# Reordering the tail of the layer-1 expert loop: weight-chunk order, TensorE order and VectorE order for the last two experts

A Trainium2 kernel in raw Bass, reviewed for correctness before it was run.

## The reference

~~~python
import jax, jax.numpy as jnp
from jax import lax
import numpy as np
D_MODEL = 1024
BATCH = 1
SEQ = 512
DEPTH = 2
GRID_W = 64
CTX_LEN = 256
N_MIXERS = 2
N_A_LAYERS = (DEPTH + N_MIXERS - 1) // N_MIXERS
N_B_LAYERS = DEPTH // N_MIXERS
D_RNN = D_MODEL
CONV_W = 4
LRU_BLOCKS = 8
LRU_BLOCK = D_RNN // LRU_BLOCKS
LRU_C = 8.0
MLA_HEADS = 16
QK_NOPE = 64
QK_ROPE = 32
QK_DIM = QK_NOPE + QK_ROPE
V_DIM = 64
Q_LORA = 384
KV_LORA = 256
ROPE_FREQS = QK_ROPE // 4
ROPE_BASE = 10000.0
Q_BLOCK = 128
ATTN_SCALE = QK_DIM ** -0.5
N_EXPERTS = 16
D_EXPERT = 1024
CAPACITY_FACTOR = 2
EPS = 1e-6
kernel_name = "hybrid_rglru_mla_ecmoe_dit"
def rmsnorm(x, g):
    xf = x.astype(jnp.float32)
    y = xf * lax.rsqrt(jnp.mean(xf * xf, axis=-1, keepdims=True) + EPS)
    return (y * g.astype(jnp.float32)).astype(x.dtype)
def adaln(cvec, w, b):
    m = jax.nn.silu(cvec) @ w + b
    return jnp.split(m[..., None, :], 6, axis=-1)
def modulate(h, shift, scale):
    return h * (1 + scale) + shift
def axial_rope(rows):
    row = jnp.broadcast_to(jnp.arange(rows)[:, None], (rows, GRID_W)).reshape(-1)
    col = jnp.broadcast_to(jnp.arange(GRID_W)[None, :], (rows, GRID_W)).reshape(-1)
    pos = jnp.stack([row, col], axis=-1).astype(jnp.float32)
    freq = ROPE_BASE ** (-jnp.arange(ROPE_FREQS, dtype=jnp.float32) / ROPE_FREQS)
    ang = pos[:, :, None] * freq
    return jnp.cos(ang), jnp.sin(ang)
def apply_rope(x, cos, sin):
    xr = x.reshape(x.shape[:-1] + (2, 2, ROPE_FREQS))
    x1 = xr[..., 0, :]
    x2 = xr[..., 1, :]
    out = jnp.stack([x1 * cos - x2 * sin, x1 * sin + x2 * cos], axis=-2)
    return out.reshape(x.shape).astype(x.dtype)
def dwconv_centred(x, w, b):
    T = x.shape[1]
    xp = jnp.pad(x, ((0, 0), (CONV_W // 2, CONV_W - 1 - CONV_W // 2), (0, 0)))
    y = xp[:, 0:T] * w[0]
    for k in range(1, CONV_W):
        y = y + xp[:, k:k + T] * w[k]
    return y + b
def rglru_direction(xc, w_g, b_g, lam, h0, reverse):
    B, T, _ = xc.shape
    xb = xc.reshape(B, T, LRU_BLOCKS, LRU_BLOCK)
    g = jnp.einsum('btnk,gnkj->gbtnj', xb, w_g).reshape(2, B, T, D_RNN) + b_g[:, None, None, :]
    r = jax.nn.sigmoid(g[0].astype(jnp.float32))
    ig = jax.nn.sigmoid(g[1].astype(jnp.float32))
    log_a = -LRU_C * r * jax.nn.softplus(-lam.astype(jnp.float32))
    a = jnp.exp(log_a)
    u = jnp.sqrt(-jnp.expm1(2.0 * log_a)) * (ig * xc.astype(jnp.float32))
    def step(h, au):
        at, ut = au
        h = at * h + ut
        return h, h
    h_last, hs = lax.scan(step, h0, (jnp.moveaxis(a, 1, 0), jnp.moveaxis(u, 1, 0)), reverse=reverse)
    return jnp.moveaxis(hs, 0, 1), h_last
def rglru_mixer(h_lat, h_ctx, w_in, conv_w, conv_b, gate_w, gate_b, lam, w_out, need_ctx):
    def branches(h):
        z = h @ w_in
        return jax.nn.gelu(z[..., :D_RNN]), dwconv_centred(z[..., D_RNN:], conv_w, conv_b)
    B = h_lat.shape[0]
    g_ctx, xc_ctx = branches(h_ctx)
    g_lat, xc_lat = branches(h_lat)
    y_lat = 0.0
    y_ctx = 0.0
    for d in range(2):
        h0 = jnp.zeros((B, D_RNN), jnp.float32)
        yc, hc = rglru_direction(xc_ctx, gate_w[d], gate_b[d], lam[d], h0, reverse=(d == 1))
        yl, _ = rglru_direction(xc_lat, gate_w[d], gate_b[d], lam[d], hc, reverse=(d == 1))
        y_lat = y_lat + yl
        y_ctx = y_ctx + yc
    out_lat = (y_lat.astype(h_lat.dtype) * g_lat) @ w_out
    out_ctx = (y_ctx.astype(h_ctx.dtype) * g_ctx) @ w_out if need_ctx else None
    return out_lat, out_ctx
def mla_qkv(h, w_in, q_norm, kv_norm, w_uq, w_ukv, cos, sin):
    B, L, _ = h.shape
    z = h @ w_in
    cq = z[..., :Q_LORA]
    ckv = z[..., Q_LORA:Q_LORA + KV_LORA]
    kr = z[..., Q_LORA + KV_LORA:]
    q = (rmsnorm(cq, q_norm) @ w_uq).reshape(B, L, MLA_HEADS, QK_DIM)
    kv = (rmsnorm(ckv, kv_norm) @ w_ukv).reshape(B, L, MLA_HEADS, QK_NOPE + V_DIM)
    q_nope, q_rope = q[..., :QK_NOPE], q[..., QK_NOPE:]
    k_nope, v = kv[..., :QK_NOPE], kv[..., QK_NOPE:]
    if cos is not None:
        q_rope = apply_rope(q_rope, cos[:, None], sin[:, None])
        kr = apply_rope(kr, cos, sin)
    k_rope = jnp.broadcast_to(kr[:, :, None, :], (B, L, MLA_HEADS, QK_ROPE))
    return (jnp.concatenate([q_nope, q_rope], axis=-1),
            jnp.concatenate([k_nope, k_rope], axis=-1), v)
def attend(q, k, v):
    s = jnp.einsum('bqhd,bkhd->bhqk', q, k).astype(jnp.float32) * ATTN_SCALE
    p = jax.nn.softmax(s, axis=-1).astype(v.dtype)
    return jnp.einsum('bhqk,bkhd->bqhd', p, v)
def mla_mixer(h_lat, h_ctx, w_in, q_norm, kv_norm, w_uq, w_ukv, w_o, cos, sin, need_ctx):
    B, T, _ = h_lat.shape
    q_lat, k_lat, v_lat = mla_qkv(h_lat, w_in, q_norm, kv_norm, w_uq, w_ukv, cos, sin)
    q_ctx, k_ctx, v_ctx = mla_qkv(h_ctx, w_in, q_norm, kv_norm, w_uq, w_ukv, None, None)
    k_all = jnp.concatenate([k_lat, k_ctx], axis=1)
    v_all = jnp.concatenate([v_lat, v_ctx], axis=1)
    nb = T // Q_BLOCK
    qb = q_lat.reshape(B, nb, Q_BLOCK, MLA_HEADS, QK_DIM).swapaxes(0, 1)
    o = lax.map(lambda qq: attend(qq, k_all, v_all), qb)
    out_lat = o.swapaxes(0, 1).reshape(B, T, MLA_HEADS * V_DIM) @ w_o
    out_ctx = None
    if need_ctx:
        Lc = h_ctx.shape[1]
        out_ctx = attend(q_ctx, k_ctx, v_ctx).reshape(B, Lc, MLA_HEADS * V_DIM) @ w_o
    return out_lat, out_ctx
def ec_moe(h, router, w_up, w_down):
    B, T, _ = h.shape
    cap = CAPACITY_FACTOR * T // N_EXPERTS
    aff = jax.nn.softmax((h @ router).astype(jnp.float32), axis=-1)
    gate, idx = lax.top_k(jnp.swapaxes(aff, 1, 2), cap)
    bidx = jnp.arange(B)[:, None, None]
    xg = h[bidx, idx]
    up = jnp.einsum('becd,edf->becf', xg, w_up)
    hid = jax.nn.silu(up[..., :D_EXPERT]) * up[..., D_EXPERT:]
    y = jnp.einsum('becf,efd->becd', hid, w_down) * gate[..., None].astype(h.dtype)
    return jnp.zeros_like(h).at[bidx, idx].add(y)
def setup_inputs(seed: int = 0) -> dict:
    key = jax.random.key(seed)
    ks = jax.random.split(key, 32)
    f32 = jnp.float32
    nrm = lambda k, shape, s: jax.random.normal(k, shape, f32) * s
    a0 = jax.random.uniform(ks[12], (N_A_LAYERS, 2, D_RNN), f32, 0.9, 0.999)
    return {
        "x": nrm(ks[0], (BATCH, SEQ, D_MODEL), 1.0),
        "c": nrm(ks[1], (BATCH, D_MODEL), 1.0),
        "ctx": nrm(ks[2], (BATCH, CTX_LEN, D_MODEL), 1.0),
        "c_ctx": nrm(ks[3], (D_MODEL,), 1.0),
        "ada_w": nrm(ks[4], (DEPTH, D_MODEL, 6 * D_MODEL), 0.5 * D_MODEL ** -0.5),
        "ada_b": nrm(ks[5], (DEPTH, 6 * D_MODEL), 0.01),
        "norm_mix": 1.0 + nrm(ks[6], (DEPTH, D_MODEL), 0.01),
        "norm_ffn": 1.0 + nrm(ks[7], (DEPTH, D_MODEL), 0.01),
        "norm_final": 1.0 + nrm(ks[8], (D_MODEL,), 0.01),
        "lru_w_in": nrm(ks[9], (N_A_LAYERS, D_MODEL, 2 * D_RNN), D_MODEL ** -0.5),
        "lru_conv_w": nrm(ks[10], (N_A_LAYERS, CONV_W, D_RNN), CONV_W ** -0.5),
        "lru_conv_b": nrm(ks[11], (N_A_LAYERS, D_RNN), 0.01),
        "lru_gate_w": nrm(ks[13], (N_A_LAYERS, 2, 2, LRU_BLOCKS, LRU_BLOCK, LRU_BLOCK), LRU_BLOCK ** -0.5),
        "lru_gate_b": nrm(ks[14], (N_A_LAYERS, 2, 2, D_RNN), 0.01),
        "lru_lambda": jnp.log(a0) - jnp.log1p(-a0),
        "lru_w_out": nrm(ks[15], (N_A_LAYERS, D_RNN, D_MODEL), D_RNN ** -0.5),
        "mla_w_in": nrm(ks[16], (N_B_LAYERS, D_MODEL, Q_LORA + KV_LORA + QK_ROPE), D_MODEL ** -0.5),
        "mla_q_norm": 1.0 + nrm(ks[17], (N_B_LAYERS, Q_LORA), 0.01),
        "mla_kv_norm": 1.0 + nrm(ks[18], (N_B_LAYERS, KV_LORA), 0.01),
        "mla_w_uq": nrm(ks[19], (N_B_LAYERS, Q_LORA, MLA_HEADS * QK_DIM), Q_LORA ** -0.5),
        "mla_w_ukv": nrm(ks[20], (N_B_LAYERS, KV_LORA, MLA_HEADS * (QK_NOPE + V_DIM)), KV_LORA ** -0.5),
        "mla_w_o": nrm(ks[21], (N_B_LAYERS, MLA_HEADS * V_DIM, D_MODEL), (MLA_HEADS * V_DIM) ** -0.5),
        "moe_router": nrm(ks[22], (DEPTH, D_MODEL, N_EXPERTS), D_MODEL ** -0.5),
        "moe_w_up": nrm(ks[23], (DEPTH, N_EXPERTS, D_MODEL, 2 * D_EXPERT), D_MODEL ** -0.5),
        "moe_w_down": nrm(ks[24], (DEPTH, N_EXPERTS, D_EXPERT, D_MODEL), D_EXPERT ** -0.5),
    }
def reference(x, c, ctx, c_ctx, ada_w, ada_b, norm_mix, norm_ffn, norm_final,
              lru_w_in, lru_conv_w, lru_conv_b, lru_gate_w, lru_gate_b, lru_lambda, lru_w_out,
              mla_w_in, mla_q_norm, mla_kv_norm, mla_w_uq, mla_w_ukv, mla_w_o,
              moe_router, moe_w_up, moe_w_down):
    T = x.shape[1]
    ROWS = T // GRID_W
    cos, sin = axial_rope(ROWS)
    for i in range(DEPTH):
        need_ctx = i < DEPTH - 1
        s1, sc1, g1, s2, sc2, g2 = adaln(c, ada_w[i], ada_b[i])
        s1c, sc1c, g1c, s2c, sc2c, g2c = adaln(c_ctx, ada_w[i], ada_b[i])
        h_lat = modulate(rmsnorm(x, norm_mix[i]), s1, sc1)
        h_ctx = modulate(rmsnorm(ctx, norm_mix[i]), s1c, sc1c)
        j = i // N_MIXERS
        if i % N_MIXERS == 0:
            o_lat, o_ctx = rglru_mixer(h_lat, h_ctx, lru_w_in[j], lru_conv_w[j], lru_conv_b[j],
                                       lru_gate_w[j], lru_gate_b[j], lru_lambda[j], lru_w_out[j], need_ctx)
        else:
            o_lat, o_ctx = mla_mixer(h_lat, h_ctx, mla_w_in[j], mla_q_norm[j], mla_kv_norm[j],
                                     mla_w_uq[j], mla_w_ukv[j], mla_w_o[j], cos, sin, need_ctx)
        x = x + g1 * o_lat
        x = x + g2 * ec_moe(modulate(rmsnorm(x, norm_ffn[i]), s2, sc2),
                            moe_router[i], moe_w_up[i], moe_w_down[i])
        if need_ctx:
            ctx = ctx + g1c * o_ctx
            ctx = ctx + g2c * ec_moe(modulate(rmsnorm(ctx, norm_ffn[i]), s2c, sc2c),
                                     moe_router[i], moe_w_up[i], moe_w_down[i])
    return rmsnorm(x, norm_final)
_drawn_inputs = setup_inputs
def setup_inputs(seed=0):
    import zlib
    import numpy as np
    out = dict(_drawn_inputs(seed))
    spreads = {}
    factors = {'ctx': 2.748,
     'ada_b': 3.467,
     'norm_mix': 8.0,
     'norm_ffn': 8.0,
     'norm_final': 36.629,
     'lru_conv_b': 5.348,
     'lru_gate_b': 8.0,
     'mla_q_norm': 22.359,
     'mla_kv_norm': 24.216}
    for name, (base, spread) in spreads.items():
        noise = np.random.default_rng([zlib.crc32(name.encode()), seed]).standard_normal(out[name].shape)
        drawn = base * np.exp(spread * noise) if base else spread * noise
        out[name] = __import__('jax').numpy.asarray(drawn.astype(out[name].dtype))
    for name, factor in factors.items():
        out[name] = (out[name] * factor).astype(out[name].dtype)
    return out
~~~

## The kernel before

This version passed the check below.

Parts that the change does not touch are left out, as marked.

~~~python
from contextlib import ExitStack
import numpy as np
import concourse.bass as bass
from concourse import mybir
ALU = mybir.AluOpType
ACT = mybir.ActivationFunctionType
F32 = mybir.dt.float32
F32R = mybir.dt.float32r
U32 = mybir.dt.uint32
AX_X = mybir.AxisListType.X
P = 128
RING = 8
BANK = 512
EPS = 1e-6
LRU_C = 8.0
GRID_W = 64
ROPE_BASE = 10000.0
class Chain:
    def __init__(self, eng, sem):
        self.eng, self.sem, self.n = eng, sem, 0
    def step(self, ins):
        self.n = self.n + 1
        ins.then_inc(self.sem, 1)
        self.eng.wait_ge(self.sem, self.n)
def build(nc, x, c, ctx, c_ctx, ada_w, ada_b, norm_mix, norm_ffn, norm_final, lru_w_in, lru_conv_w, lru_conv_b,
          lru_gate_w, lru_gate_b, lru_lambda, lru_w_out, mla_w_in, mla_q_norm, mla_kv_norm, mla_w_uq, mla_w_ukv,
          mla_w_o, moe_router, moe_w_up, moe_w_down, rope, out):
    TL, D = x.shape[1], x.shape[2]
    TC = ctx.shape[1]
    T = TL + TC
    KD = D // P
    TLT, TT = TL // P, T // P
    L, E = moe_router.shape[0], moe_router.shape[2]
    F = moe_w_down.shape[2]
    CAPL, CAPC = 2 * TL // E, 2 * TC // E
    CAP = [CAPL + CAPC, CAPL]
    FFT = [TT, TLT]
    QL, KVL = mla_q_norm.shape[1], mla_kv_norm.shape[1]
    ROPE = mla_w_in.shape[2] - QL - KVL
    H = 16
    NOPE = mla_w_uq.shape[2] // H - ROPE
    QK = NOPE + ROPE
    VD = mla_w_ukv.shape[2] // H - NOPE
    HG = 4
    NG = H // HG
    LAG = 3
    KQ, KKV = QL // P, KVL // P
    FQ = ROPE // 4
    SCALE = float(QK) ** -0.5
    CONV = lru_conv_w.shape[1]
    MODW = 2 * D
    MZ = QL + KVL + ROPE
    MLA_K = [(0, 3), (3, 6), (6, 8)]
    assert (D, TL, TC, T, F) == (1024, 512, 256, 768, 1024) and CAPL % 8 == 0 and CAPC % 8 == 0 and CONV == 4
    mods = nc.dram_tensor("mods", [L, 2, 6 * D], F32).ap()
    stream = nc.dram_tensor("stream", [T, D], F32).ap()
    normed = nc.dram_tensor("normed", [T, D], F32).ap()
    NCH = 21
    EARLY = (14, 15, 16, 17, 18, 19, 20)
    chunks, slot_loads, slot_turns = [], [0] * NCH, [0] * NCH
    place = {}
    def chunk(name, slot):
        place[name] = (slot, slot_loads[slot] + 1, slot_turns[slot] + 1)
        chunks.append((name, slot, slot_turns[slot]))
        slot_loads[slot] += 1
        slot_turns[slot] += 1
    def opened(slots):
        for slot in slots:
            slot_turns[slot] += 1
    blocks = [("u", 0), ("u", 1)]
    for n in range(KD):
        blocks.append(("g", n))
        if n + 2 < KD:
            blocks.append(("u", n + 2))
    at_block = {b: p for p, b in enumerate(blocks)}
    def in_name(p):
        kind, n = blocks[p]
        return ("lru_in", n // 2 + (KD // 2 if kind == "u" else 0))
    SIDE = [(1, 0, 4), (1, 4, 8), (2, 0, 3), (2, 3, 6), (2, 6, 8), (3, 0, 3), (3, 3, 6), (3, 6, 8)]
    plan = [("in", 0), ("in", 1)]
    for n in range(KD):
        g, k0, k1 = SIDE[n]
        beside = [("ada", g, k) for k in range(k0, k1)]
        if n == 0:
            plan += beside + [("gate", n, 0), ("gate", n, 1)]
        elif n < KD - 1:
            plan += [("gate", n, 0)] + beside[0:3] + [("gate", n, 1)] + beside[3:]
        else:
            plan += [("gate", n, 0), ("gate", n, 1)] + beside
        plan.append(("in", at_block["g", n]))
        if k1 == KD:
            plan.append(("turn", g))
        if n + 2 < KD:
            plan.append(("in", at_block["u", n + 2]))
    def plan_chunk(item):
        return {"in": lambda: in_name(item[1]), "gate": lambda: ("gate", item[2]), "ada": lambda: item, "turn": lambda: None}[item[0]]()
    last_use = {plan_chunk(item): i for i, item in enumerate(plan)}
    free_at = [k - KD for k in range(RING)]
    for k in range(KD):
        chunk(("ada", 0, k), k)
    for i, item in enumerate(plan):
        name = plan_chunk(item)
        if name is not None and name not in place:
            slot = min(range(RING), key=lambda q: free_at[q])
            assert free_at[slot] < i
            chunk(name, slot)
            free_at[slot] = last_use[name]
    for j in range(4):
        slot = min(range(RING), key=lambda q: free_at[q])
        chunk(("lru_out", j), slot)
        free_at[slot] = len(plan) + j
    Y_SLOT = min(range(RING), key=lambda q: free_at[q])
    opened([Y_SLOT])
    free_at[Y_SLOT] = len(plan) + 4 + KD
    for k in range(KD):
        slot = min([q for q in range(RING) if q != Y_SLOT], key=lambda q: free_at[q])
        chunk(("ada", 4, k), slot)
        free_at[slot] = len(plan) + 4 + k
    def expert_order(lay):
        up = [[("up", lay, e, k) for k in range(KD)] for e in range(E)]
        down = [[("down", lay, e, c) for c in range(4)] for e in range(E)]
        order = up[0] + up[1]
        for e in range(E - 2):
            order += down[e] + up[e + 2]
        return order + down[E - 2] + down[E - 1]
    now = len(plan) + 100
    opened(range(RING, NCH))
    free_at += [now] * (NCH - RING)
    def queue(names, slots):
        nonlocal now
        for name in names:
            slot = min(slots, key=lambda q: free_at[q])
            chunk(name, slot)
            now += 1
            free_at[slot] = now
    queue(expert_order(0), range(NCH))
    queue([("ada", 5, k) for k in range(KD)], range(RING, NCH))
    for j in range(3):
        chunk(("mla_in", j), j)
    for j in range(KQ):
        chunk(("uq", j), 3 + j)
    for j in range(KKV):
        chunk(("ukv", j), 6 + j)
    for j in range(4):
        chunk(("w_o", j), j)
    opened(EARLY)
    WO_SLOTS = (4, 5)
    opened(WO_SLOTS)
    for slot in range(NCH):
        free_at[slot] = now + (2 if slot < 4 or slot in WO_SLOTS else 0 if slot < RING else 1 if slot in EARLY else 3)
    now += 4
    queue(expert_order(1), range(NCH))
    with ExitStack() as es:
        def sb(name, shape, dt=F32, st=es):
            return st.enter_context(nc.sbuf_tensor("sb_" + name, shape, dt))
        def sem(name):
            return es.enter_context(nc.semaphore(name))
        wide = es.enter_context(nc.psum_tensor("wide", [P, 4, BANK], F32))
        duo = es.enter_context(nc.psum_tensor("duo", [P, 2, BANK], F32))
        turned = es.enter_context(nc.psum_tensor("turned", [P, 2, BANK], F32))
        def phase(*tensors):
            st = ExitStack()
            made = [sb(n, s, d, st) for n, s, d in tensors]
            return st, made
        st, (ring_r,) = phase(("ring_r", [P, RING, 2048], F32R))
        st.close()
        ring = sb("ring", [P, RING, 2048])
        ident = sb("ident", [P, P])
        eps = sb("eps", [P, 1])
        pA = sb("pA", [P, 48])
        pB = sb("pB", [P, 96])
        modc = [sb("modc0", [P, 96]), sb("modc1", [P, 96])]
        cols = sb("cols", [P, 14, KD])
        st, (hidT1,) = phase(("hidT1", [P, 4, P], F32))
        st.close()
        router = sb("router", [P, L, KD, 2 * E])
        logit_parts = sb("logit_parts", [P, P])
        logits = sb("logits", [P, TT, E])
        stat = sb("stat", [P, 3, TT])
        lam = sb("lam", [P, 8, 16])
        idx_t = sb("idx_t", [P, E], U32)
        gate_t = sb("gate_t", [P, E])
        mx = sb("mx", [P, 4, TT])
        marks = sb("marks", [P, 64])
        aff = sb("aff", [P, TT, E])
        aff2 = sb("aff2", [P, 2, 3 * E])
        st, (rowsA, rowsB) = phase(("rowsA", [P, P], F32), ("rowsB", [P, P], F32))
        st.close()
        st, (k_wlo0,) = phase(("k_wlo0", [P, HG * NOPE], F32R))
        st.close()
        affT = sb("affT", [3 * E, 2 * P])
        top_i = sb("top_i", [3 * E, CAPL], U32)
        first = sb("first", [3 * E, 1])
        st, (k_wlo1,) = phase(("k_wlo1", [P, HG * NOPE], F32R))
        st.close()
        lists = sb("lists", [3 * E, 4, CAPL])
        merged = sb("merged", [CAPL, 4, 3 * E])
        ahead = sb("ahead", [CAPL, 2, E])
        pair_u = sb("pair_u", [P, E // 2], U32)
        pair_idx = sb("pair_idx", [P, E // 2])
# ... lines 201 to 264 left out
        LAST = [(0, 1), (1, 1), (0, 0), (1, 0), (2, 1), (3, 1), (2, 0), (3, 0)]
# ... lines 266 to 311 left out
        NCONST = 16
# ... lines 313 to 318 left out
        B_CONV, B_CB, B_GB, B_LAM = 0, CONV * KD, CONV * KD + KD, CONV * KD + KD + 4 * KD
        B_QN = B_LAM + 2 * KD
        B_KVN = B_QN + KQ
        NB = B_KVN + KKV
        N_COL = [[0, 1], [2, 3], [4, 5], [6, None]]
# ... lines 324 to 332 left out
        Y = areaY
        RT, XT, IT = units[:, 0:3, :], units[:, 3:6, :], units[:, 6:9, :]
        SQ, XC = units[:, 9:11, :], units[:, 11:13, :]
# ... lines 336 to 361 left out
        EARLY_K = [KD - 1, KD - 2]
# ... lines 363 to 417 left out
        def _(sp):
# ... lines 419 to 427 left out
            def load(name, slot, before):
# ... lines 429 to 450 left out
                elif name[0] == "ukv":
                    src = mla_w_ukv[0, name[1] * P:(name[1] + 1) * P, :]
                elif name[0] == "up":
                    src = moe_w_up[name[1], name[2], name[3] * P:(name[3] + 1) * P, :]
                elif name[0] == "down":
                    src = moe_w_down[name[1]].rearrange("e (c p r) n -> e c p (r n)", p=P, r=2)[name[2], name[3]]
                sp.dma_start(dst, src).then_inc(landed[slot], 16)
# ... lines 458 to 479 left out
            for name, slot, before in chunks:
                if name == ("up", 0, 0, 4):
                    sp.wait_ge(s_gath, 16)
                if name == ("down", 1, 0, 3):
                    sp.wait_ge(s_gath, 16 * E + 16)
                if name == ("uq", 0):
# ... lines 486 to 488 left out
                if name[0] == "ada" and name[2] == KD - 1:
                    load_bias(name[1])
                if name[0] in ("up", "down") and name[1] == 1 and slot in direct:
                    direct.remove(slot)
                    left_slot(slot)
# ... lines 494 to 505 left out
        def _(pe):
            mm = nc.tensor.matmul
            def arrived(name):
                slot, n, _ = place[name]
                pe.wait_ge(landed[slot], 16 * n)
            def turn(dst, src, plain=False):
                n = src.shape[0]
                if plain:
# ... lines 514 to 627 left out
            def out_project(lay, s, names):
                n_t = FFT[lay]
                pe.wait_ge(s_router, 16 * L)
                def first_two():
                    lhs, w = [out_lhs(lay, t) for t in range(2)], [out_w(lay, k) for k in range(KD)]
                    for k in range(KD):
# ... lines 634 to 636 left out
                        for t in range(2):
                            for n in range(2):
                                mm(wide[:, 2 * t + n, :], lhs[t][1][:, k, :], w[k][1][:, n * BANK:(n + 1) * BANK], start=k == 0, stop=False)
                    for t in range(2):
                        pe.wait_ge(s_hlo, L0[lay] + t + 1)
                        for k in range(KD):
                            for n in range(2):
                                mm(wide[:, 2 * t + n, :], lhs[t][2][:, k, :], w[k][1][:, n * BANK:(n + 1) * BANK], start=False, stop=False)
                    for t in range(2):
                        for k in range(KD):
                            if t == 0:
                                pe.wait_ge(s_wlo, W0[lay] + k + 1)
                            for n in range(2):
                                ins = mm(wide[:, 2 * t + n, :], lhs[t][1][:, k, :], w[k][2][:, n * BANK:(n + 1) * BANK],
                                         start=False, stop=k == KD - 1)
                        ins.then_inc(s_o[lay], 1)
                def product(t, k0, k1):
# ... lines 654 to 748 left out
            def experts(lay):
                M = CAP[lay]
                done = lay * E
                MT = M if lay == 0 else P
# ... lines 753 to 760 left out
                def add_rows(p, t, halves=(0, 1)):
                    if t == 0 and halves[0] == 0:
                        pe.wait_ge(s_ylo, p + 1)
                    for n in halves:
# ... lines 765 to 767 left out
                        half = slice(n * BANK, (n + 1) * BANK)
                        mm(wide[:, 2 + n, :], pick[:, t * P:(t + 1) * P], ye_hi[:, half], start=True, stop=False)
                        mm(wide[:, 2 + n, :], pick[:, t * P:(t + 1) * P], ye_lo[:, half], start=False, stop=True).then_inc(s_acc, 1)
                def up(e, first):
                    pe.wait_ge(s_xgT, (done + (e if lay == 0 else e // 2)) * 2 + 2)
                    if not first:
                        pe.wait_ge(s_hid, done + e)
                    mine = xT[:, :, 0:CAPL] if lay == 0 else xT1[:, :, e % 2 * CAPL:(e % 2 + 1) * CAPL]
                    for group in range(0, KD, KD):
                        for k in range(group, group + KD):
                            arrived(("up", lay, e, k))
                            w = ring_at(("up", lay, e, k))
                            for s in range(2):
                                for n in range(2):
                                    at = (2 * s + n) * BANK
                                    ins = mm(wide[n * CAPL:(n + 1) * CAPL, s, :], mine[:, k, :], w[:, at:at + BANK],
                                             start=k == 0, stop=k == KD - 1)
                            if lay == 1:
                                ins.then_inc(used[place["up", lay, e, k][0]], 1)
                            if lay == 1 and e == E - 1 and k >= 2:
                                for j in ((k - 2,) if k < 6 else (2 * k - 8, 2 * k - 7)):
                                    add_rows(E // 2 - 2, j // 2, (j % 2,))
                        if lay == 0:
                            for k in range(group, group + KD):
                                w = ring_at(("up", lay, e, k))
                                for n in range(4):
                                    ins = mm(wide[n * CAPC:(n + 1) * CAPC, 2, :], xT[:, k, CAPL:M], w[:, n * BANK:(n + 1) * BANK],
                                             start=k == 0, stop=k == KD - 1)
                                ins.then_inc(used[place["up", lay, e, k][0]], 1)
                def turn_hid(e, parts):
                    banks = duo if lay == 0 and e == 0 else turned
                    pe.wait_ge(s_hid, done + e + 1)
                    if banks is turned:
                        pe.wait_ge(s_xgT, 2 * done + parts)
                    if lay == 0:
                        for kk in range(4):
                            at = 2 * P * (kk // 2) + kk % 2
                            turn(banks[:, 1, kk * P:(kk + 1) * P], hid_c[:, at:at + 2 * P - 1:2])
                    for kk in range(4):
                        at = 2 * P * (kk // 2) + kk % 2
                        ins = turn(banks[:, 0, kk * P:(kk + 1) * P], hidn[lay][:, at:at + 2 * P - 1:2])
                    ins.then_inc(s_hidtr, 1)
                def add_last_rows():
                    for j, (t, n) in enumerate(LAST):
                        pe.wait_ge(s_ye[1], 2 * E - n)
                        pe.wait_ge(s_added, TLT * (E - 2) + j - 1)
                        mm(wide[:, 2 + j % 2, :], pick[:, t * P:(t + 1) * P].bitcast(F32), ye1[:, n * BANK:(n + 1) * BANK],
                           start=True, stop=True).then_inc(s_acc, 1)
                def down(e):
                    lat, both = (duo[:, 0, :], duo[:, 1, :]) if e < E - 1 else (wide[:, 0, :], wide[:, 1, :])
                    pe.wait_ge(s_hidT, done + e + 1)
                    if lay == 0 and e < E - 1:
                        pe.wait_ge(s_ye[0], e + 1)
                    elif 1 <= e < E - 1:
                        pe.wait_ge(s_ye[1], 2 * e)
                    for h in range(2):
                        for c in (2 * h, 2 * h + 1):
                            arrived(("down", lay, e, c))
                            w = ring_at(("down", lay, e, c)).rearrange("p (r n) -> p r n", r=2)
                            for r in range(2):
                                for n in range(2):
                                    ins = mm(lat[n * CAPL:(n + 1) * CAPL, :], hidnT[lay][:, 2 * (c % 2) + r, h * CAPL:(h + 1) * CAPL],
                                             w[:, r, n * BANK:(n + 1) * BANK], start=c == 0 and r == 0, stop=c == 3 and r == 1)
                            if lay == 1:
                                ins.then_inc(used[place["down", lay, e, c][0]], 1)
                                if e >= 2 and e % 2 == 0 and e < E - 2:
                                    add_rows(e // 2 - 1, c)
                    if lay == 0:
                        for c in range(4):
                            w = ring_at(("down", lay, e, c)).rearrange("p (r n) -> p r n", r=2)
                            for r in range(2):
                                for n in range(2):
                                    at = (2 * r + n) * CAPC
                                    ins = mm(both[at:at + CAPC, :], hidT_c[:, 2 * (c % 2) + r, c // 2 * CAPC:(c // 2 + 1) * CAPC],
                                             w[:, r, n * BANK:(n + 1) * BANK], start=c == 0, stop=c == 3)
                            ins.then_inc(used[place["down", lay, e, c][0]], 1)
                turn_rows(0, None)
                if lay == 0:
                    pe.wait_ge(s_modcol, 5)
                idle_products(wide[:, 3, :], 9 if lay == 0 else 6)
                up(0, True)
                if lay == 0:
                    turn_rows(1, None)
                    idle_products(wide[:, 3, :], 8)
                turn_hid(0, 4 if lay == 0 else 2)
                for i in range(E - 2):
                    up(i + 1, False)
                    if lay == 0 or i % 2 == 0:
                        turn_rows(i + 2, i + 1)
                    down(i)
                    turn_hid(i + 1, i * 2 + 6 if lay == 0 else i // 2 * 2 + 4)
                up(E - 1, False)
                down(E - 2)
                turn_hid(E - 1, 2 * E if lay == 0 else E)
                down(E - 1)
                if lay == 1:
                    add_last_rows()
            pe.wait_ge(s_sig, 2 * KD)
            idle_products(duo[:, 0, :], 20)
            out_project(0, 1, [("lru_out", j) for j in range(4)])
            turn_choice(0)
            experts(0)
            for k in range(KD):
                ada_chunk(5, k)
            turn_mods(5)
            idle_products(duo[:, 0, :], 48)
            turn_tile(2, 0)
            idle_products(duo[:, 0, :], 5)
            turn_tile(2, 1)
            idle_products(duo[:, 0, :], 7)
            for step in range(TT + 1):
                if step < TT:
                    t = step
                    if t >= 2:
                        pe.wait_ge(s_cqn, t - 1)
                    else:
                        pe.wait_ge(s_ye[0], E + 1)
                        pe.wait_ge(s_modcol, 6)
                    pe.wait_ge(s_hlo, MLA_L0 + t + 1)
                    b = 2 * (t % 2)
                    _, lhs_hi, lhs_lo = mla_lhs(t)
                    for k in range(KD):
                        if t == 0:
                            pe.wait_ge(s_wlo, MLA_W0 + k + 1)
                        _, w_hi, w_lo = mla_w(k)
                        for i, (lhs, w) in enumerate(((lhs_hi, w_hi), (lhs_lo, w_hi), (lhs_hi, w_lo))):
                            edge = dict(start=k == 0 and i == 0, stop=k == KD - 1 and i == 2)
                            if t < TLT:
                                mm(wide[:, b, 0:QL], lhs[:, k, :], w[:, 0:QL], **edge)
                            ins = mm(wide[:, b + 1, 0:MZ - QL], lhs[:, k, :], w[:, QL:MZ], **edge)
                        if t == TT - 1 and k in (2, 5):
                            ins.then_inc(used[place[("mla_in", k // 3)][0]], 1)
                    ins.then_inc(s_mz, 1)
                    if step + 2 < TT:
                        turn_tile(2, step + 2)
                if step >= 1:
                    t = step - 1
                    pe.wait_ge(s_cqn, t + 1)
                    if step == TT - 2:
                        idle_products(wide[:, 2, :], 10)
                    if t >= 1:
                        pe.wait_ge(s_cqT, t)
                    for k in range(KQ if t < TLT else 0):
                        turn(duo[:, 0, k * P:(k + 1) * P], cqn[:, t % 2, k * P:(k + 1) * P])
                    for k in range(KKV):
                        ins = turn(duo[:, 1, k * P:(k + 1) * P], cqn[:, t % 2, QL + k * P:QL + (k + 1) * P])
                        if step == TT and k == 0:
                            ins.then_inc(used[place[("mla_in", 2)][0]], 1)
                    ins.then_inc(s_cqtr, 1)
            pe.wait_ge(s_krr, 7 * TLT + 1)
            for t in range(TT):
                ins = turn(wide[:, t // 4, t % 4 * P:(t % 4 + 1) * P], krope[:, t, :])
            ins.then_inc(s_krt, 1)
            pe.wait_ge(s_cqT, TT)
            for g in range(NG):
                def k_project(j):
                    pe.wait_ge(*((s_kT, g * 4 + (j + 1)) if j else (s_OT, g * 2 + 2)))
                    if j == 0:
                        pe.wait_ge(s_wlo, GW0 + GW * (g + 1))
                    pair, cols_, n = key_job(j)
                    out = duo[:, 1, 0:n]
                    for k in range(KKV):
                        w_hi = kv_hi[:, k, 0, 2 * pair:2 * pair + 2, :].rearrange("p h n -> p (h n)")
                        w_lo = (k_wlo0, k_wlo1)[k][:, 2 * pair * NOPE:(2 * pair + 2) * NOPE]
                        c_hi, c_lo = ckvT[:, k, cols_], ckv_lo[:, cols_.start // P:cols_.stop // P, k, :]
                        ins = mm(out, w_hi, c_hi, start=k == 0, stop=False)
                        if g == NG - 1 and j == TLT - 2 and k == 0:
                            ins.then_inc(used[place["uq", KQ - 1][0]], 1)
                        mm(out, w_lo, c_hi, start=False, stop=False)
                        ins = mm(out.rearrange("p (t n) -> p t n", n=P), w_hi, c_lo, start=False, stop=k == KKV - 1)
                    ins.then_inc(s_kv, 1)
                def v_project(t):
# ... lines 940 to 1028 left out
                U = HG * TLT
# ... lines 1030 to 1047 left out
        def _(act):
# ... lines 1049 to 1219 left out
            def experts(lay):
                M = CAP[lay]
                done = lay * E
                def silu(e):
                    slot, _, n = place["up", lay, e, KD - 1]
                    act.wait_ge(used[slot], n)
                    ins = fn(sig[lay][:], wide[:, 0, :], ACT.Silu)
# ... lines 1227 to 1229 left out
                def hidden(e):
# ... lines 1231 to 1234 left out
                    fn(hidnT[lay][:], banks[:, 0, :].rearrange("p (k m) -> p k m", k=4), ACT.Copy).then_inc(s_hidT, 1)
                def output_rows(e):
                    slot, _, n = place["down", lay, e, 3]
                    act.wait_ge(used[slot], n)
                    lat, both, rows_out = (duo[:, 0, :], duo[:, 1, :], ye) if e < E - 1 else (wide[:, 0, :], wide[:, 1, :], xg)
# ... lines 1240 to 1258 left out
                for i in range(E - 2):
                    silu(i + 1)
                    if lay == 0:
                        output_rows(i)
                    hidden(i + 1)
                    if lay == 1 and i % 2:
# ... lines 1265 to 1267 left out
                if lay == 0:
                    output_rows(E - 2)
                    output_rows(E - 1)
            norm_and_logits(0)
            experts(0)
# ... lines 1273 to 1406 left out
        def _(dve):
# ... lines 1408 to 1598 left out
            EARLY_R = (CAPL - CAPC) // 8
# ... lines 1600 to 1618 left out
            def choose(lay):
                M = CAP[lay]
# ... lines 1621 to 1649 left out
                    chain.step(v.tensor_tensor(pair_u[CAPL:P, :], ahead[:, 1, 1:E:2], merged[:, 2, E + 1:2 * E:2], ALU.add))
                mark(s_sel, 1)
                open_experts(lay)
                if lay == 0:
                    ada_read(4)
                    mod_columns(4)
            def experts(lay):
                M = CAP[lay]
                done = lay * E
                MT = M if lay == 0 else P
                def pair_rows(p):
                    for part in range(2) if p else (1,):
                        dve.wait_ge(s_xgtr, (E + p) * 2 + (part + 1))
                        for k in range(4 * part, 4 * part + 4):
                            ins = v.tensor_scalar(xT1[:, k, :], turned[:, part, (k % 4) * P:(k % 4 + 1) * P],
                                                  cols[:, 6, k:k + 1], cols[:, 13, k:k + 1], ALU.mult, ALU.add)
                        ins.then_inc(s_xgT, 1)
                def rows(e):
                    for part in range(2):
                        dve.wait_ge(s_xgtr, (done + e) * 2 + (part + 1))
                        k = slice(4 * part, 4 * part + 4)
                        chain.step(v.tensor_tensor(
                            xT[:, k, 0:M], turned[:, part, 0:4 * MT].rearrange("p (k m) -> p k m", k=4)[:, :, 0:M], mod_a[:, k, 0:M], ALU.mult))
                        v.tensor_tensor(xT[:, k, 0:M], xT[:, k, 0:M], mod_b[:, k, 0:M], ALU.add).then_inc(s_xgT, 1)
                def hidden(e):
                    dve.wait_ge(s_silu, done + e + 1)
                    ins = v.tensor_tensor(hidn[lay][:], wide[:, 1, :], sig[lay][:], ALU.mult)
                    if lay == 0:
                        c = slice(2 * CAPC, 4 * CAPC)
                        ins = v.tensor_tensor(hid_c[c, :], wide[c, 2, :], sg_c[c, :], ALU.mult)
                    ins.then_inc(s_hid, 1)
                def output_rows(e):
                    lat, both, rows_out = (duo[:, 0, :], duo[:, 1, :], ye) if e < E - 1 else (wide[:, 0, :], wide[:, 1, :], xg)
                    gate = gate_t[:, e:e + 1]
                    slot, _, n = place["down", lay, e, 3]
                    dve.wait_ge(used[slot], n)
                    if lay == 1:
                        own = slice(e % 2 * CAPL, (e % 2 + 1) * CAPL)
                        for n in (1, 0):
                            src, half = slice(n * CAPL, (n + 1) * CAPL), slice(n * BANK, (n + 1) * BANK)
                            v.scalar_tensor_tensor(ye1[own, half], lat[src, :], gate_t[src, e:e + 1], gffn1[src, half],
                                                   ALU.mult, ALU.mult).then_inc(s_ye[1], 1)
                        return
                    if e < E - 1:
                        dve.wait_ge(s_scat, e * 16 + 32)
                    v.scalar_tensor_tensor(rows_out[0:CAPL, 0:BANK], lat[0:CAPL, :], gate[0:CAPL], gffn[0:CAPL, 0:BANK], ALU.mult, ALU.mult)
                    dve.wait_ge(s_yhi, done + e + 1)
                    c = slice(CAPL, M)
                    chain.step(v.tensor_tensor(yc[c, 0:BANK], yc[c, 0:BANK], both[c, :], ALU.add))
                    chain.step(v.tensor_tensor(rows_out[c, BANK:D], yc[c, BANK:D], yd[c, :], ALU.add))
                    v.scalar_tensor_tensor(rows_out[c, 0:BANK], yc[c, 0:BANK], gate[c], gffn[c, 0:BANK], ALU.mult, ALU.mult)
                    v.scalar_tensor_tensor(rows_out[0:M, BANK:D], rows_out[0:M, BANK:D], gate[0:M], gffn[0:M, BANK:D],
                                           ALU.mult, ALU.mult).then_inc(s_ye[lay], 1)
                def rows_lo(p):
                    dve.wait_ge(s_yhi, E + p + 1)
                    v.tensor_tensor(ye_lo[:], ye1[:], ye_hi[:].bitcast(F32), ALU.subtract).then_inc(s_ylo, 1)
                def add_pair(p):
                    for t in range(TLT):
                        for n in range(2):
                            added(2 * (TLT * p + t) + n, t, n, 2 + n)
                    pick_rows(p + 1)
                if lay == 1:
                    pair_rows(0)
                    hidden(0)
                    dve.wait_ge(s_bcast[0], 48)
                    for i in range(E - 2):
                        if i >= 2 and i % 2 == 0:
                            rows_lo(i // 2 - 1)
                        hidden(i + 1)
                        if i % 2 == 0:
                            pair_rows(i // 2 + 1)
                        if i >= 2 and i % 2 == 0:
                            add_pair(i // 2 - 1)
                        output_rows(i)
                    rows_lo(E // 2 - 2)
                    add_pair(E // 2 - 2)
                    hidden(E - 1)
                    output_rows(E - 2)
                    output_rows(E - 1)
                    return
                rows(0)
                hidden(0)
                rows(1)
                dve.wait_ge(s_scat, 32)
                for i in range(E - 2):
                    hidden(i + 1)
                    rows(i + 2)
                    output_rows(i)
                hidden(E - 1)
                output_rows(E - 2)
                output_rows(E - 1)
            def residual_norm(lay):
                s, n = 2 * lay + 1, FFT[lay]
                out_weights_lo(lay, 0, 1)
                out_lhs_lo(lay, 0)
                out_lhs_lo(lay, 1)
                out_weights_lo(lay, *range(2, KD))
                if lay == 0:
                    mod_columns(3)
                def logits_sum(t):
                    dve.wait_ge(s_logt, LG0[lay] + t + 1)
                    v.tensor_reduce(logits[:, t, :], duo[:, 1, 0:P].rearrange("p (j e) -> p e j", j=4)[:, 0:E, :],
                                    AX_X, ALU.add).then_inc(s_logr, 1)
                if lay == 0:
                    for t in range(4):
                        residual(0, s, t)
                        out_lhs_lo(0, t + 2)
                        normed_tile(s, t)
                        if t >= 1:
                            modulate(s, t - 1)
                        if t == 3:
                            logits_sum(0)
                    modulate(s, 3)
                    logits_sum(1)
                    residual(0, s, 4)
                    logits_sum(2)
                    normed_tile(s, 4)
                    logits_sum(3)
                    dve.wait_ge(s_logr, 4)
                    shift_logits(0, TLT)
                    shares(0, TLT, 1)
                    dve.wait_ge(s_afft, 1)
                    v.tensor_copy(affT[0:2 * E], turned[0:2 * E, 0, 0:2 * P]).then_inc(s_affl, 1)
                    dve.wait_ge(s_affl, 1)
                    for r in range(EARLY_R - 1):
                        sort_round(r, slice(0, 2 * E))
                    residual(0, s, 5)
                    modulate(s, 4)
                    normed_tile(s, 5)
                    modulate(s, 5)
                    logits_sum(4)
                    sort_round(EARLY_R - 1, slice(0, 2 * E))
                    logits_sum(5)
                    dve.wait_ge(s_logr, 6)
                    return
                for step in range(n + 3):
                    if step < n:
                        residual(lay, s, step)
                        if step + 2 < n:
                            out_lhs_lo(lay, step + 2)
                        if step == n - 1:
                            modulate(s, step - 1)
                        normed_tile(s, step)
                    if 1 <= step <= n and step != n - 1:
                        modulate(s, step - 1)
                    if step >= 3:
                        logits_sum(step - 3)
                dve.wait_ge(s_logr, LG0[1] + n)
            residual_norm(0)
            choose(0)
            experts(0)
            ada_read(5)
            mod_columns(5)
# ... lines 1803 to 1874 left out
            for g in range(NG):
# ... lines 1876 to 1923 left out
                U = HG * TLT
# ... lines 1925 to 1976 left out
        def _(pool):
# ... lines 1978 to 2039 left out
            def experts(lay):
                M = CAP[lay]
# ... lines 2042 to 2106 left out
INPUTS = ["x", "c", "ctx", "c_ctx", "ada_w", "ada_b", "norm_mix", "norm_ffn", "norm_final", "lru_w_in", "lru_conv_w",
# ... lines 2108 to 2114 left out
def kernel(**inputs):
    import concourse.bacc as bacc
    from concourse.bass_utils import run_bass_kernel_spmd
    nc = bacc.Bacc("TRN2", target_bir_lowering=False, num_devices=1, dynamic_dma_scratch_size=2048)
    arrays = {name: np.ascontiguousarray(inputs[name]) for name in INPUTS}
    arrays["rope"] = rope_table(inputs["x"].shape[1], 8)
    args = [nc.dram_tensor(name, a.shape, mybir.dt.from_np(a.dtype), kind="ExternalInput").ap() for name, a in arrays.items()]
    out = nc.dram_tensor("out", inputs["x"].shape, F32, kind="ExternalOutput").ap()
# ... lines 2123 to 2126 left out
~~~

## The change

In layer 1 the second-to-last expert's down projection now runs before the last expert's up projection. TensorE therefore has work that is ready while the pair-6 rows are being split for the scatter-add that rides inside `up(E - 1)`. The weight stream in `expert_order` follows the same new order. VectorE evacuates expert E-2 right after `rows_lo`, ahead of the pair's residual adds. Layer 0 keeps its old order.

~~~diff
--- before.py
+++ after.py
@@ -119,11 +119,15 @@
     def expert_order(lay):
         up = [[("up", lay, e, k) for k in range(KD)] for e in range(E)]
         down = [[("down", lay, e, c) for c in range(4)] for e in range(E)]
         order = up[0] + up[1]
-        for e in range(E - 2):
+        for e in range(E - 2 - lay):
             order += down[e] + up[e + 2]
-        return order + down[E - 2] + down[E - 1]
+        if lay:
+            order += down[E - 3] + down[E - 2] + up[E - 1]
+        else:
+            order += down[E - 2]
+        return order + down[E - 1]
     now = len(plan) + 100
     opened(range(RING, NCH))
     free_at += [now] * (NCH - RING)
     def queue(names, slots):
@@ -855,10 +859,14 @@
                     if lay == 0 or i % 2 == 0:
                         turn_rows(i + 2, i + 1)
                     down(i)
                     turn_hid(i + 1, i * 2 + 6 if lay == 0 else i // 2 * 2 + 4)
-                up(E - 1, False)
-                down(E - 2)
+                if lay == 0:
+                    up(E - 1, False)
+                    down(E - 2)
+                else:
+                    down(E - 2)
+                    up(E - 1, False)
                 turn_hid(E - 1, 2 * E if lay == 0 else E)
                 down(E - 1)
                 if lay == 1:
                     add_last_rows()
@@ -1721,11 +1729,11 @@
                         if i >= 2 and i % 2 == 0:
                             add_pair(i // 2 - 1)
                         output_rows(i)
                     rows_lo(E // 2 - 2)
+                    output_rows(E - 2)
                     add_pair(E // 2 - 2)
                     hidden(E - 1)
-                    output_rows(E - 2)
                     output_rows(E - 1)
                     return
                 rows(0)
                 hidden(0)
~~~

## The check

The check is the build for the chip, then a run in the instruction-level simulator with its race detector on. The run must end, and the outputs must be finite and agree with the reference within bounds. The ways it can end:

A. it passes
B. a data race: two accesses to the same memory (SBUF, PSUM or DRAM) that nothing orders, a PSUM bank conflict among them
C. a semaphore race: a wait that different increments can meet, or an increment or clear that is not ordered with a wait and can change what the wait sees
D. deadlock or hang: instructions wait on each other for ever, whether the build finds the cycle, the simulator stops, or the run times out
E. NaN or inf turns up in an output or on the way
F. wrong values: finite, but they differ from the reference by more than the check allows
G. a read of memory that was never written or still holds another tile's data, or an access out of bounds
H. the build refuses the kernel: no space, an operand or instruction that the hardware rules do not allow, or a check of the builder such as low-precision accumulation
I. the chip stops the program with an error

## The review, before the run

Numbers used: E=16, CAPL=64, TLT=4, and `done`=16 in layer 1.

**Weight stream against consumption.** For `lay=1`, `range(E - 2 - lay)` gives e=0..12, so the list ends ..., down12, up14, down13, down14, up15, down15. TensorE runs up14, down13 (i=13), then down14, up15, down15. The two agree. For `lay=0` the list still ends down13, up15, down14, down15, as before. Every chunk appears once and the total is unchanged. `queue` hands out slots by position, so `place` gives consistent load and turn numbers. A slot's previous occupant is always consumed earlier by TensorE, so the in-order loader cannot stall on a later chunk.

**Deadlock at the tail.**
- `down(14)` waits for `s_hidT` >= 31, which is ScalarE `hidden(14)` after `turn_hid(14)`. It also waits for `s_ye[1]` >= 28, which is `output_rows(13)` at i=13. Neither needs up15.
- `down(14)` carries no `add_rows`, because of `e < E - 2`.
- `up(15)` waits for `s_xgT` >= 48, from `pair_rows(7)` at i=12. It also waits for `s_hid` >= 31, from `hidden(14)`.
- At k=2, `up(15)` waits for `s_ylo` >= 7. `rows_lo(6)` needs the ScalarE split of pair 6, which needs the rows of expert 13, already produced.
- VectorE `output_rows(14)` waits on `used` for the last down-14 chunk. TensorE now raises it before up15, so VectorE reaches `add_pair(6)` and drains the banks that `add_rows` refills. The VectorE and TensorE moves belong together: the old TensorE order with the new VectorE order would have locked, because up15's adds need `add_pair(6)`.
- `hidden(15)` needs `silu(15)`, then up15, then the adds, all of which come earlier in VectorE order.

**PSUM.**
- `down(14)` uses `duo[:, 0]`, freed by the `s_ye[1]` >= 28 wait.
- up15 uses wide banks 0 and 1, freed by `s_hid` >= 31.
- The adds use wide banks 2 and 3, while VectorE reads `duo` for expert 14. These are different banks.
- `down(15)` uses wide bank 0 after `turn_hid(15)` has waited for `s_hid` >= 32.
- `turned[:, 0]` is rewritten by `turn_hid(15)` only after `down(14)` has waited for `s_hidT` >= 31.

**SBUF reuse.**
- `hidnT`: ScalarE `hidden(15)` follows `turn_hid(15)`, which follows `down(14)` on TensorE.
- `sig` and `hidn`: the writes for expert 15 follow up15, hence `hidden(14)` and `turn_hid(14)`.
- `pick`: `pick_rows(7)` still follows all `s_acc` waits of `add_pair(6)`. It still precedes `output_rows(15)`, whose counts 31 and 32 are what `add_last_rows` waits for.
- `s_added` reaches 56 after pair 6. The last rows wait for 55+j, starting on bank 2, whose final read is the 55th add.

**Least trusted place: `ye1`.** `output_rows(14)` overwrites `ye1[0:64]`, which holds expert 12's rows.
- The pair-6 `add_rows` read `ye_hi` and `ye_lo`.
- ScalarE's read of `ye1` is closed by `rows_lo(6)` waiting for `s_yhi` >= 23.
- Another reader is `rows_lo(6)` itself, directly before the overwrite. Earlier pairs had `add_pair` between them, which gave a round trip through `s_ylo` and `s_acc`. Now only VectorE program order separates the read from the write; the wait on `used` does not depend on `rows_lo`.
- This is a write after a read on one in-order engine. The Trainium skill's VectorE page documents the unsafe case as a same-engine read after write. Here the later write enters the pipeline behind the earlier read. A detector that demands a semaphore for this direction too would report it.

**Semaphores.** `s_ye[1]` is raised by VectorE alone in unchanged expert order (14, then 15), and `used` is raised by TensorE in slot-turn order. No wait gains a second producer.

**Numerics and operand rules.** The operands and the additions to each residual tile are the same, in the same order. No new instruction form appears.

Chances: A 0.79, B 0.10, C 0.02, D 0.04, E 0.01, F 0.02, G 0.01, H 0.01, I 0.00.
Forecast: A.

## The result

The version failed with a data race.

~~~text
RaceCondition: Single-core race (core 0)
WRITE(sb_ye1) without proper synchronization with prior op WRITE(sb_ye_lo) which is DVE instruction #1374, but this WRITE is only synchronized with DVE instructions through #1373.
Prior Instruction I-13211 : DVE TensorTensor wait:S[s_yhi]>=23 out=[dt.float32r@sb_ye_lo_set:[[1024, 128], [1, 1024]]] in=[dt.float32@sb_ye1_set:[[1024, 128], [1, 1024]], dt.float32@sb_ye_hi_set:[[1024, 128], [1, 1024]]] op=AluOpType.subtract  update:S[s_ylo]++1
Current Instruction I-13213 : DVE TensorScalarPtr wait:S[used2]>=29 out=[dt.float32@sb_ye1_set+512:[[1024, 64], [1, 512]]] in=[dt.float32@duo_set+65536:[[1024, 64], [1, 512]], dt.float32@sb_gate_t_set+1038:[[16, 64], [1, 1]], dt.float32@sb_gffn1_set+66048:[[1024, 64], [1, 512]]] op0=AluOpType.mult reverse0=False op1=AluOpType.mult reverse1=False apply_transpose=False is_tensor_scalar_addr=False is_scalar_tensor_tensor=True is_tensor_tensor_scan=False negate_second_output=False  update:S[s_ye1]++1
~~~

## The repair

A later version passed the same check. Against the failing version:

~~~diff
--- before.py
+++ after.py
@@ -1724,20 +1724,20 @@
                         if i >= 2 and i % 2 == 0:
                             rows_lo(i // 2 - 1)
                         hidden(i + 1)
                         if i % 2 == 0:
                             pair_rows(i // 2 + 1)
                         if i >= 2 and i % 2 == 0:
                             add_pair(i // 2 - 1)
                         output_rows(i)
                     rows_lo(E // 2 - 2)
+                    add_pair(E // 2 - 2)
                     output_rows(E - 2)
-                    add_pair(E // 2 - 2)
                     hidden(E - 1)
                     output_rows(E - 1)
                     return
                 rows(0)
                 hidden(0)
                 rows(1)
                 dve.wait_ge(s_scat, 32)
                 for i in range(E - 2):
                     hidden(i + 1)
~~~

## Why

**The two instructions.** The prior instruction is `rows_lo(6)`. It subtracts `ye_hi` from `ye1` into `ye_lo` and waits `s_yhi` >= 23, which is `E + p + 1` with p=6. The current instruction is the first write of `output_rows(14)`. Its `gate_t` offset 1038 is partition 64, column 14. Its output starts at `ye1` offset 512 on 64 partitions, which is the n=1 half for `own` = 0:64. The message names the prior access as `WRITE(sb_ye_lo)`. `ye_lo` lies on the bytes of `ye1`, so the memory in conflict is `ye1`, which that op reads and, as `ye_lo`, also writes.

**Why nothing orders them.** In the changed VectorE code `output_rows(E - 2)` directly follows `rows_lo(E // 2 - 2)`. Between them stands only `dve.wait_ge(used[slot], n)`, printed as `used2` >= 29. TensorE raises that count on the last chunk of `down(14)`. Before its products, `down(14)` waits for `s_ye[1]` >= 2·14 = 28.

VectorE raises `s_ye[1]` twice per expert, so 28 is the second write of `output_rows(13)`. In code order that is the VectorE instruction just before `rows_lo(6)`. This fits the message: synchronized "through #1373", while `rows_lo(6)` is #1374. The checker gives no credit for VectorE's program order in this write after a write.

**What ordered them before.** `rows_lo(6)` announces itself through `s_ylo`. The reader shown is `add_rows`, which waits `s_ylo` >= p + 1 = 7 in `up(15)` at k=2. The earlier version had three routes back to VectorE:
- `add_pair(6)` stood between the two. It consumes the products that `add_rows` issues, which raise `s_acc`.
- `hidden(15)` also stood between the two. It waits `s_silu` >= 32, which `silu(15)` must raise (that line is left out above). `silu(15)` waits for the last chunk of `up(15)`, which TensorE issues after the `s_ylo` wait.
- TensorE ran `up(15)` before `down(14)`, so the `used` increment itself came after the `s_ylo` wait.

The change removed all three. Swapping TensorE took `s_ylo` out of the history of `used`, and the VectorE move put `add_pair(6)` and `hidden(15)` after the write.

**The repair.** It moves `add_pair(E // 2 - 2)` back between `rows_lo` and `output_rows(E - 2)`. VectorE then waits for products that TensorE issued after seeing `s_ylo` = 7, so the write to `ye1` is ordered behind `rows_lo(6)` and behind those products, which read `ye_lo`. The body of `added` is left out above, so its exact wait is not visible. That the version passes shows the ordering is there. This is real semaphore ordering and not a silenced check.

**What could stay.** The new `expert_order`, the TensorE swap in layer 1, and `output_rows(E - 2)` ahead of `hidden(E - 1)` all stay in the version that passed. The TensorE swap and the move ahead of `hidden(E - 1)` are harmless once `add_pair` stands between, though each did remove one of the three covers. The layer-0 branches keep their old order.

**Not settled.** The n=0 write of the same call had no further wait and would presumably have been reported too, but the run stopped at the first. Keeping the changed order and adding `dve.wait_ge(s_ylo, E // 2 - 1)` before `output_rows(E - 2)` would order only these two instructions (not run); it would not keep the overwrite behind the pair-6 `add_rows`, which read `ye_lo`. No timing of either order is shown.

## On a chip

In the hold model on the Trainium skill's VectorE page, the write takes its SBUF inputs from quadrant 2 (partition 64) while `rows_lo` read from quadrant 0, so it is held until earlier Vector instructions finish. That page calls this a model, its measured same-engine hazard is read-after-write, and nothing shown ran this pair on a chip.

## The review in hindsight

The review named the two instructions and chose another letter. Under "Least trusted place" it found `ye1`, `rows_lo(6)` as a reader, the lost `add_pair` round trip, and that "the wait on `used` does not depend on `rows_lo`". Those are the two instructions of the reported race, but the access reported is the write of `ye_lo` by `rows_lo(6)`, not its read of `ye1`.

One step that went wrong is "This is a write after a read on one in-order engine", followed by treating a detector that wants a semaphore in this direction as unlikely (B at 0.10); the other is taking `ye_lo` for memory apart from `ye1`. The check is a race detector, so chip behaviour did not decide it. That the detector credits engine order for write-after-read was assumed without any line or run behind it.

The code gave a hint. In every earlier trip with `rows_lo`, `add_pair` lay between the read and `output_rows`, so the passing version never showed this pattern on `ye1` without a semaphore. The review also did not say that the old TensorE order had put the `s_ylo` wait ahead of the `used` increment, or that `hidden(15)` had stood before the write as well. The change therefore cut three edges. The numbers `s_ye[1]` >= 28 and `output_rows(13)` would have placed the known history exactly one instruction short.

The deadlock, stream and PSUM tracing did not conflict with the run.

## What to carry to other kernels

When instructions of one engine are reordered, list for each overwritten buffer its last reader, including readers on the same engine, and find the semaphore path from that reader to the overwrite. This race detector did not credit VectorE program order for a write after a write to the same bytes. When another engine is reordered too, recompute what each wait implies, because a count that used to carry an edge transitively may no longer do so.
